# A change to a kernel

A Trainium2 kernel in Tile for eight cores. Each change is traced through the code before it is run; then its result is given, and at the end why.

## The reference

~~~python
import jax, jax.numpy as jnp
from jax import lax
import numpy as np
D_MODEL = 1024
BATCH = 1
SEQ = 1024
DEPTH = 2
N_A_LAYERS = DEPTH // 2
N_B_LAYERS = DEPTH - N_A_LAYERS
CHUNK = 128
GMLP_WIDTH = 2 * D_MODEL
GMLP_GROUPS = 8
N_HEADS = 16
HEAD_DIM = D_MODEL // N_HEADS
D_FF = 4 * D_MODEL
Q_BLOCK = 128
MOD_INIT = 0.5
EPS = 1e-6
kernel_name = "yoco_gmlp_stickbreaking_hybrid"
def _rmsnorm(x, g):
    xf = x.astype(jnp.float32)
    y = xf * lax.rsqrt(jnp.mean(xf * xf, axis=-1, keepdims=True) + EPS)
    return (y * g.astype(jnp.float32)).astype(x.dtype)
def _modulate(h, shift, scale):
    return h * (1 + scale[:, None, :]) + shift[:, None, :]
def _gmlp_mixer(h, w_in, v_norm_g, w_s, b_s, w_out):
    B, S, _ = h.shape
    uv = jax.nn.gelu(h @ w_in, approximate=False)
    u, v = jnp.split(uv, 2, axis=-1)
    v = _rmsnorm(v, v_norm_g)
    n_chunks = S // CHUNK
    v = v.reshape(B, n_chunks, CHUNK, GMLP_GROUPS, GMLP_WIDTH // GMLP_GROUPS)
    w_causal = jnp.tril(w_s)
    z = jnp.einsum("gts,bnsgc->bntgc", w_causal, v) + b_s.T[None, None, :, :, None]
    z = z.reshape(B, S, GMLP_WIDTH)
    return (u * z) @ w_out
def _stick_breaking(q, k, v):
    S = q.shape[2]
    scale = HEAD_DIM ** -0.5
    outs = []
    for blk in range(S // Q_BLOCK):
        t0 = blk * Q_BLOCK
        n_keys = t0 + Q_BLOCK
        qb = q[:, :, t0:n_keys]
        kb = k[:, :, :n_keys]
        vb = v[:, :, :n_keys]
        z = jnp.einsum("bhtd,bhsd->bhts", qb, kb,
                       preferred_element_type=jnp.float32) * scale
        t_pos = t0 + jnp.arange(Q_BLOCK)[:, None]
        s_pos = jnp.arange(n_keys)[None, :]
        causal = s_pos < t_pos
        log_beta = jax.nn.log_sigmoid(z)
        log_keep = jnp.where(causal, jax.nn.log_sigmoid(-z), 0.0)
        between = lax.cumsum(log_keep, axis=3, reverse=True) - log_keep
        weights = jnp.where(causal, jnp.exp(log_beta + between), 0.0)
        outs.append(jnp.einsum("bhts,bhsd->bhtd", weights.astype(vb.dtype), vb))
    return jnp.concatenate(outs, axis=2)
def setup_float32(seed: int = 0) -> dict:
    key = jax.random.key(0)
    ks = jax.random.split(key, 20)
    D = D_MODEL
    W = GMLP_WIDTH
    def nrm(k, shape, s):
        return jax.random.normal(k, shape, jnp.float32) * s
    return {
        "x": nrm(ks[0], (BATCH, SEQ, D), 1.0),
        "c": nrm(ks[1], (BATCH, D), 1.0),
        "mod_w": nrm(ks[2], (DEPTH, D, 6 * D), MOD_INIT * D ** -0.5),
        "mod_b": nrm(ks[3], (DEPTH, 6 * D), 0.02),
        "norm_g": 1.0 + nrm(ks[4], (DEPTH, 2, D), 0.02),
        "mlp_w_up": nrm(ks[5], (DEPTH, D, D_FF), D ** -0.5),
        "mlp_w_down": nrm(ks[6], (DEPTH, D_FF, D), D_FF ** -0.5),
        "a_w_in": nrm(ks[7], (N_A_LAYERS, D, 2 * W), D ** -0.5),
        "a_v_norm_g": 1.0 + nrm(ks[8], (N_A_LAYERS, W), 0.02),
        "a_w_spatial": nrm(ks[9], (N_A_LAYERS, GMLP_GROUPS, CHUNK, CHUNK), CHUNK ** -0.5),
        "a_b_spatial": 1.0 + nrm(ks[10], (N_A_LAYERS, GMLP_GROUPS, CHUNK), 0.02),
        "a_w_out": nrm(ks[11], (N_A_LAYERS, W, D), W ** -0.5),
        "kv_mod_w": nrm(ks[12], (D, 2 * D), MOD_INIT * D ** -0.5),
        "kv_mod_b": nrm(ks[13], (2 * D,), 0.02),
        "kv_norm_g": 1.0 + nrm(ks[14], (D,), 0.02),
        "kv_w": nrm(ks[15], (D, 2 * D), D ** -0.5),
        "k_norm_g": 1.0 + nrm(ks[16], (HEAD_DIM,), 0.02),
        "b_w_q": nrm(ks[17], (N_B_LAYERS, D, D), D ** -0.5),
        "q_norm_g": 1.0 + nrm(ks[18], (N_B_LAYERS, HEAD_DIM), 0.02),
        "b_w_out": nrm(ks[19], (N_B_LAYERS, D, D), D ** -0.5),
    }
def reference_float32(x, c, mod_w, mod_b, norm_g, mlp_w_up, mlp_w_down, a_w_in, a_v_norm_g,
              a_w_spatial, a_b_spatial, a_w_out, kv_mod_w, kv_mod_b, kv_norm_g, kv_w,
              k_norm_g, b_w_q, q_norm_g, b_w_out):
    B, S, D = x.shape
    k_shared = None
    v_shared = None
    for layer in range(DEPTH):
        mod = c @ mod_w[layer] + mod_b[layer]
        sh1, sc1, g1, sh2, sc2, g2 = jnp.split(mod, 6, axis=-1)
        h = _modulate(_rmsnorm(x, norm_g[layer, 0]), sh1, sc1)
        if layer < N_A_LAYERS:
            i = layer
            y = _gmlp_mixer(h, a_w_in[i], a_v_norm_g[i], a_w_spatial[i],
                            a_b_spatial[i], a_w_out[i])
        else:
            j = layer - N_A_LAYERS
            q = (h @ b_w_q[j]).reshape(B, S, N_HEADS, HEAD_DIM)
            q = _rmsnorm(q, q_norm_g[j]).transpose(0, 2, 1, 3)
            o = _stick_breaking(q, k_shared, v_shared)
            y = o.transpose(0, 2, 1, 3).reshape(B, S, D) @ b_w_out[j]
        x = x + g1[:, None, :] * y
        h = _modulate(_rmsnorm(x, norm_g[layer, 1]), sh2, sc2)
        y = jnp.square(jax.nn.relu(h @ mlp_w_up[layer])) @ mlp_w_down[layer]
        x = x + g2[:, None, :] * y
        if layer == N_A_LAYERS - 1:
            kv_shift, kv_scale = jnp.split(c @ kv_mod_w + kv_mod_b, 2, axis=-1)
            hk = _modulate(_rmsnorm(x, kv_norm_g), kv_shift, kv_scale)
            k_all, v_all = jnp.split(hk @ kv_w, 2, axis=-1)
            k_shared = _rmsnorm(k_all.reshape(B, S, N_HEADS, HEAD_DIM),
                                k_norm_g).transpose(0, 2, 1, 3)
            v_shared = v_all.reshape(B, S, N_HEADS, HEAD_DIM).transpose(0, 2, 1, 3)
    return x
_drawn_inputs = setup_float32
def setup_float32(seed=0):
    import zlib
    import numpy as np
    out = dict(_drawn_inputs(seed))
    spreads = {}
    factors = {'norm_g': 2.775,
     'a_v_norm_g': 8.0,
     'a_b_spatial': 7.583,
     'kv_mod_b': 6.496,
     'kv_norm_g': 8.0,
     'k_norm_g': 8.0,
     'q_norm_g': 8.0}
    for name, (base, spread) in spreads.items():
        noise = np.random.default_rng([zlib.crc32(name.encode()), seed]).standard_normal(out[name].shape)
        drawn = base * np.exp(spread * noise) if base else spread * noise
        out[name] = __import__('jax').numpy.asarray(drawn.astype(out[name].dtype))
    for name, factor in factors.items():
        out[name] = (out[name] * factor).astype(out[name].dtype)
    return out
def setup_inputs():
    return {k: jnp.asarray(v).astype(jnp.bfloat16) for k, v in setup_float32(0).items()}
def reference(**inputs):
    out = reference_float32(**{k: v.astype(jnp.float32) for k, v in inputs.items()})
    return jax.tree.map(lambda v: v.astype(jnp.bfloat16), out)
~~~

## The kernel

This version passes the check below.

~~~python
from contextlib import ExitStack
import concourse.bass as bass
from concourse import mybir
from concourse.masks import make_identity
ACT = mybir.ActivationFunctionType
ALU = mybir.AluOpType
ENG = mybir.EngineType
BF = mybir.dt.bfloat16
F16 = mybir.dt.float16
F32 = mybir.dt.float32
G = [list(range(8))]
EPS = 1e-6
ALL8 = ("core_a", "core_b", "hbm")
def input_shard_spec():
    return {
        "mlp_w_up": (None, None, ALL8),
        "mlp_w_down": (None, ALL8, None),
        "a_w_spatial": (None, ALL8, None, None),
        "a_b_spatial": (None, ALL8, None),
        "a_v_norm_g": (None, ALL8),
        "a_w_out": (None, ALL8, None),
        "b_w_q": (None, None, ALL8),
        "b_w_out": (None, ALL8, None),
    }
def kernel(tc, ins, outs):
    nc = tc.nc
    out = outs[0]
    pid = nc.sync.partition_id()
    with ExitStack() as es:
        const = es.enter_context(tc.sbuf_pool(name="const", bufs=1))
        wp = es.enter_context(tc.sbuf_pool(name="wp", bufs=1))
        act = es.enter_context(tc.sbuf_pool(name="act", bufs=2))
        mwp_stack = ExitStack()
        mwp = mwp_stack.enter_context(tc.sbuf_pool(name="mwp", bufs=1))
        pp = es.enter_context(tc.psum_pool(name="pp", bufs=4))
        pa = es.enter_context(tc.psum_pool(name="pa", bufs=2))
        def dep(inst, on, sync):
            kind = mybir.DependencyClass.Sync if sync else mybir.DependencyClass.NoSync
            tc.add_manual_dep(inst.ins, on.ins.name,
                              mybir.DependencyInfo(kind, mybir.DependencyReason.DATA), reason="order")
        def rows128(ap):
            return ap.rearrange("(k p) -> k p", p=128)
        def kp(ap):
            return ap.rearrange("(k p) c -> p k c", p=128)
        mw, modb = {}, {}
        def load_mod(i, src, bsrc, n, off, gate=None, pool=mwp, tag=None):
            mw[i] = pool.tile([128, 8, 128 * n], BF, name=f"mw{i}", tag=tag or f"mw{i}")
            modb[i] = const.tile([8, 128], BF, name=f"modb{i}")
            d = nc.sync.dma_start(out=mw[i][:], in_=kp(src)[:, :, bass.ds(pid * (128 * n) + off, 128 * n)])
            if gate is not None:
                dep(d, gate, True)
            nc.sync.dma_start(out=modb[i][0:n, :], in_=rows128(bsrc[bass.ds(pid * (128 * n) + off, 128 * n)]))
        cvec = const.tile([8, 128], BF, name="cvec")
        vec = const.tile([34, 128], BF, name="vec")
        vec2 = const.tile([32, 128], BF, name="vec2")
        xrow = act.tile([128, 4, 1024], BF, name="xrow", tag="hk", bufs=1)
        xr = const.tile([128, 1024], BF, name="xr")
        w_in = wp.tile([128, 8, 512], BF, name="w_in")
        w_in_d = kp(ins["a_w_in"][0, :, :])
        ws = const.tile([128, 128], BF, name="ws")
        bsp = const.tile([128, 128], BF, name="bsp")
        def load_x(eng, n):
            eng.dma_start(out=xrow[:, 2 * n:2 * n + 2, :],
                          in_=ins["x"][0, 256 * n:256 * n + 256, :].rearrange("(n p) d -> p n d", p=128))
        nc.scalar.dma_start(out=cvec[:], in_=rows128(ins["c"][0, :]))
        load_x(nc.scalar, 0)
        nc.scalar.dma_start(out=vec[32:34, :], in_=rows128(ins["a_v_norm_g"][0, :]))
        nc.scalar.dma_start(out=vec[0:32, :], in_=rows128(ins["norm_g"][:, :, :].flatten()))
        nc.vector.memset(vec2[:], 0.0)
        up, dn = {}, {}
        wqkv = wo = None
        for l in range(1):
            up[l] = wp.tile([128, 8, 512], BF, name=f"up{l}")
            dn[l] = wp.tile([128, 4, 1024], BF, name=f"dn{l}")
        w_out = wp.tile([128, 2, 1024], BF, name="w_out")
        def load_up(l, gate):
            if l == 1:
                up[l] = wp.tile([128, 8, 512], BF, name=f"up{l}")
            dep(nc.sync.dma_start(out=up[l][:], in_=kp(ins["mlp_w_up"][l, :, :])), gate, True)
        def load_dn(l, gate):
            if l == 1:
                dn[l] = wp.tile([128, 4, 1024], BF, name=f"dn{l}")
            dep(nc.sync.dma_start(out=dn[l][:], in_=kp(ins["mlp_w_down"][l, :, :])), gate, True)
        def load_qkv(gate):
            nonlocal wqkv, wo
            t = wp.tile([128, 4096], BF, name="wqkvo", tag="w_in")
            w = wqkv = t[:, 0:3072].rearrange("p (k c) -> p k c", k=8)
            wo = t[:, 3072:4096]
            dep(nc.sync.dma_start(out=w[:, :, 256:384], in_=kp(ins["b_w_q"][0, :, :])), gate, True)
            kvd = kp(ins["kv_w"][:, :])
            for s in range(2):
                nc.sync.dma_start(out=w[:, :, 128 * s:128 * s + 128],
                                  in_=kvd[:, :, bass.ds(pid * 128 + 1024 * s, 128)])
            nc.sync.dma_start(out=wo, in_=ins["b_w_out"][0, :, :])
        ident = const.tile([128, 128], BF, name="ident")
        make_identity(nc, ident[:])
        ident16 = const.tile([128, 128], F16, name="ident16")
        onesD = const.tile([128, 128], BF, name="onesD")
        nc.vector.memset(onesD[:], 1.0 / 1024)
        bones = const.tile([128, 128], BF, name="bones")
        nc.vector.memset(bones[:], 0.0)
        for e in range(2):
            nc.vector.memset(bones[64 * e:64 * e + 64, 64 * e:64 * e + 64], 1.0 / 64)
        def mask(name, dt, op, fill, base, cm):
            t = const.tile([128, 128], dt, name=name)
            nc.gpsimd.memset(t[:], 0.0 if fill else 1.0)
            nc.gpsimd.affine_select(out=t[:], in_=t[:], compare_op=op, fill=fill, base=base,
                                    pattern=[[-cm, 128]], channel_multiplier=cm)
            return t
        tri = mask("tri", BF, ALU.is_ge, 0.0, 0, 1)
        tric = mask("tric", BF, ALU.is_gt, 0.0, 0, -1)
        keepb = mask("keepb", BF, ALU.is_gt, 0.0, 0, -1)
        keep = mask("keep", F16, ALU.is_gt, 0.0, 0, -1)
        nc.gpsimd.tensor_copy(ident16[:], ident[:])
        epsb = const.tile([128, 1], F32, name="epsb")
        nc.vector.memset(epsb[:], EPS)
        mhalf = const.tile([128, 4], F32, name="mhalf")
        nc.gpsimd.memset(mhalf[:], -0.5)
        def ps_mm(dtype=F32, shape=(128, 512)):
            return pp.tile(list(shape), dtype, name="mm")
        def ps_az(dtype=F32, shape=(128, 512)):
            return pa.tile(list(shape), dtype, name="az", bufs=3)
        chain = [None]
        def exchange(dst, src, stream, **word):
            reducing = "reduce" in word
            with tc.collective(replica_groups=G, shared_outs=[dst], shared_ins=[src] if reducing else [],
                               sems=1, stream=stream) as cc:
                inc = cc.remote_dma_broadcast_einops(dst, src, remote_sem=cc.sems[0], **word)
                cc.wait_inc(cc.sems[0], inc, acquire=[dst], acquire_for_writing=[src] if reducing else [])
            if chain[0] is not None:
                dep(cc.last_trigger, chain[0], False)
                if reducing:
                    for ready in cc.barrier_signals:
                        tc.add_manual_dep(ready, chain[0].ins.name,
                                          mybir.DependencyInfo(mybir.DependencyClass.NoSync,
                                                               mybir.DependencyReason.DATA), reason="order")
            chain[0] = cc.last_trigger
            return cc.last_trigger
        def allgather(dst, src, stream):
            return exchange(dst, src, stream, repeat="R p f -> S p R f")
        def rscatter(dst, src, stream):
            return exchange(dst, src, stream, reduce="R p (S a) f -> S p (a f)", op=ALU.add, sizes={"S": 8})
        def alltoall(dst, src, stream):
            return exchange(dst, src, stream, rearrange="R p S f -> S p R f")
        gemv_last = [None, None]
        def gemv(*groups):
            tot = sum(n for _, n in groups)
            i0 = groups[0][0]
            ps = ps_az(F32, (128, 8))
            o = 0
            for i, n in groups:
                for b in range(n):
                    for k in range(8):
                        nc.tensor.matmul(ps[:, o + b:o + b + 1], mw[i][:, k, 128 * b:128 * b + 128], cT[:, k:k + 1],
                                         start=(k == 0), stop=False)
                    nc.tensor.matmul(ps[:, o + b:o + b + 1], modb[i][0:n, :], ident[0:n, b:b + 1],
                                     start=False, stop=True)
                o += n
            return gather_vectors(ps, groups, tot, i0)
        def gather_vectors(ps, groups, tot, i0):
            mine = const.tile([128, tot], F32, name=f"mm_{i0}")
            gemv_last[0] = nc.vector.tensor_copy(mine[:], ps[:, 0:tot])
            every = const.tile([128, 8, tot], F32, name=f"me_{i0}")
            gemv_last[1] = allgather(every[:], mine[:], "s")
            def vectors():
                res, o = [], 0
                for i, n in groups:
                    if len(groups) == 1:
                        flat = every[:].rearrange("p r b -> p (r b)")
                    else:
                        t = const.tile([128, 8, n], F32, name=f"mv_{i}")
                        nc.vector.tensor_copy(t[:], every[:, :, o:o + n])
                        flat = t[:].rearrange("p r b -> p (r b)")
                    res += [flat[:, 8 * v:8 * v + 8] for v in range(n)]
                    o += n
                return res
            return vectors
        c32 = const.tile([128, 8, 32], BF, name="c32")
        nc.vector.memset(c32[:], 0.0)
        sel = const.tile([128, 1], BF, name="sel")
        nc.vector.memset(sel[:], 0.0)
        for j in range(4):
            nc.vector.memset(sel[32 * j:32 * j + 1, :], 1.0)
        def gemv_rows(*groups):
            hls = []
            for i, n in groups:
                ps = ps_az()
                for kk in range(2):
                    for j in range(4):
                        nc.tensor.matmul(ps[32 * j:32 * j + 32, 0:128 * n], c32[:, 4 * kk + j, :], mw[i][:, 4 * kk + j, :],
                                         start=(kk == 0), stop=(kk == 1), skip_group_check=True)
                hl = act.tile([128, 2, 512], BF, name="mhl", tag="relu")
                nc.scalar.copy(hl[:, 0, 0:128 * n], ps[:, 0:128 * n])
                nc.vector.tensor_tensor(hl[:, 1, 0:128 * n], ps[:, 0:128 * n], hl[:, 0, 0:128 * n], ALU.subtract)
                hls.append(hl)
            def columns():
                tot = sum(n for _, n in groups)
                i0 = groups[0][0]
                ps = ps_az(F32, (128, 8))
                o = 0
                for (i, n), hl in zip(groups, hls):
                    for b in range(n):
                        for m in range(2):
                            nc.tensor.matmul(ps[:, o + b:o + b + 1], hl[:, m, 128 * b:128 * b + 128], sel[:],
                                             start=(m == 0), stop=False)
                        nc.tensor.matmul(ps[:, o + b:o + b + 1], modb[i][0:n, :], ident[0:n, b:b + 1],
                                         start=False, stop=True)
                    o += n
                return gather_vectors(ps, groups, tot, i0)
            return columns
        def scaled(dst_name, sc, g):
            a = const.tile([128, 8], F32, name=dst_name)
            nc.vector.scalar_tensor_tensor(a[:], sc, 1.0, g, ALU.add, ALU.mult)
            return a[:]
        xT = []
        pending = {0: [], 1: []}
        def absorb(h, count=8):
            todo, pending[h] = pending[h][:count], pending[h][count:]
            for kind, t, k0, nk in todo:
                x = xT[h][:, k0:k0 + nk, :].rearrange("p k f -> p (k f)")
                if kind == "fold":
                    nc.vector.tensor_tensor(x, x, t, ALU.add)
                else:
                    ps = ps_mm()
                    for r in range(8):
                        nc.tensor.matmul(ps[:, 0:64 * nk], ident[:], t[:, r, :], start=(r == 0), stop=(r == 7))
                    nc.vector.tensor_tensor(x, x, ps[:, 0:64 * nk], ALU.add)
        def rsqrt_act(dst, src, scale):
            nc.scalar.activation(dst, src, ACT.Ln, scale=scale, bias=epsb[:])
            nc.scalar.activation(dst, dst, ACT.Exp, scale=-0.5)
        def lnexp():
            nc.scalar.preload_act_table_set("natural_log_exp_and_others")
        nst = {}
        def norm_a(h, a=None):
            absorb(h)
            sq = act.tile([128, 8, 64], BF, name="nsq", bufs=1)
            nc.scalar.activation(sq[:], xT[h][:], ACT.Square)
            xa = None
            if a is not None:
                xa = act.tile([128, 8, 64], F32, name="nxa", bufs=1)
                nc.vector.tensor_tensor(xa[:], xT[h][:], a.unsqueeze(2).to_broadcast([128, 8, 64]), ALU.mult)
            nst[h] = sq, xa
        def norm_b(h, s=None, split=False):
            sq, xa = nst[h]
            ps = ps_mm(F32, (128, 64))
            for k in range(8):
                nc.tensor.matmul(ps[:], onesD[:], sq[:, k, :], start=(k == 0), stop=(k == 7))
            rstd = act.tile([128, 64], F32, name="nrstd")
            rsqrt_act(rstd[:], ps[:], 1.0)
            own = act.tile([128, 8, 64], BF, name="nown")
            every = act.tile([128, 8, 512], BF, name="nall")
            step = 4 if split else 8
            rb = rstd[:].unsqueeze(1).to_broadcast([128, step, 64])
            for k in range(0, 8, step):
                ks = slice(k, k + step)
                if s is None:
                    nc.vector.tensor_tensor(own[:, ks, :], xT[h][:, ks, :], rb, ALU.mult)
                else:
                    nc.vector.tensor_tensor(xa[:, ks, :], xa[:, ks, :], rb, ALU.mult)
                    nc.vector.tensor_tensor(own[:, ks, :], xa[:, ks, :],
                                            s[:, ks].unsqueeze(2).to_broadcast([128, step, 64]), ALU.add)
                trig = allgather(every[:, :, 64 * k:64 * k + 64 * step], own[:, ks, :].rearrange("p k f -> p (k f)"),
                                 "CDEF"[2 * h + k // 4] if split else "AB"[h])
            return every, trig
        cnt = [0]
        def evict_scaled(dst, ps, g, on_act=True):
            cnt[0] += 1
            if on_act:
                return nc.scalar.activation(dst, ps, ACT.Copy, scale=g)
            return nc.vector.tensor_scalar(dst, ps, g, None, ALU.mult)
        def rf(t):
            return t.rearrange("p (r f) -> p r f", r=8)
        def project(h, lhs, rhss, gate, pieces=(8,), a2a=False, hooks={}, streams=None,
                    on_act=True, split_last=False):
            n = len(rhss)
            last, k0, p = None, 0, 0
            if not isinstance(a2a, tuple):
                a2a = (a2a,) * len(pieces)
            part = act.tile([128, 4096], BF, name="part")
            if any(a2a):
                recv = act.tile([128, 4096], BF, name="recv", tag="hT", bufs=1)
            def piece(t, k0, nk):
                return t[:, 512 * k0:512 * (k0 + nk)].rearrange("p (s f) -> p s f", s=8)
            lead = {1: 1, 2: 3, 4: 2}[n]
            tiles8 = {}
            def matmuls(k, i0, i1):
                if split_last and k == 7:
                    tiles8[k] = ps_mm(F32, (128, 256)), ps_mm(F32, (128, 256))
                    for c in range(2):
                        for i in range(n):
                            nc.tensor.matmul(tiles8[k][c][:], lhs(i, k), rhss[i][:, 256 * c:256 * c + 256],
                                             start=(i == 0), stop=(i == n - 1))
                    return
                if i0 == 0:
                    tiles8[k] = ps_mm()
                for i in range(i0, i1):
                    nc.tensor.matmul(tiles8[k][:], lhs(i, k), rhss[i], start=(i == 0), stop=(i == n - 1))
            for k in range(8):
                if lead == 1:
                    matmuls(k, 0, n)
                elif k < lead:
                    for kk in range(lead if k == 0 else 0):
                        matmuls(kk, 0, n - 1)
                    matmuls(k, n - 1, n)
                else:
                    matmuls(k, 0, n)
                ps = tiles8.pop(k)
                nk, kk = pieces[p], k - k0
                src = piece(part, k0, nk)
                dst, g = src[:, :, 64 * kk:64 * kk + 64], gate[:, k:k + 1]
                if split_last and k == 7:
                    quarters = [q[:].rearrange("p (r f) -> p r f", r=4) for q in ps]
                    nc.vector.tensor_scalar(dst[:, 0:4, :], quarters[0], g, None, ALU.mult)
                    nc.scalar.activation(dst[:, 4:8, :], quarters[1], ACT.Copy, scale=g)
                else:
                    evict_scaled(dst, rf(ps[:]), g, k in on_act if isinstance(on_act, tuple) else on_act and cnt[0] % 2 == 0)
                if kk == nk - 1:
                    stream = streams[p] if streams else "AB"[h]
                    if a2a[p]:
                        red = piece(recv, k0, nk)
                        last = alltoall(red, src, stream)
                    else:
                        red = act.tile([128, 64 * nk], BF, name=f"red{nk}")[:]
                        last = rscatter(red, src, stream)
                    pending[h].append(("a2a" if a2a[p] else "fold", red, k0, nk))
                    k0, p = k + 1, p + 1
                if k in hooks:
                    hooks[k]()
            return last
        def mlp(h, l, every, gate, hooks={}, **kw):
            hid = act.tile([128, 4, 512], BF, name="hid")
            for i in range(4):
                ps = ps_mm()
                for k in range(8):
                    nc.tensor.matmul(rf(ps[:]), up[l][:, k, 128 * i:128 * i + 128],
                                     every[:, :, 64 * k:64 * k + 64], start=(k == 0), stop=(k == 7))
                    if ("up", i, k) in hooks:
                        hooks["up", i, k]()
                r = act.tile([128, 512], F32, name="relu")
                nc.scalar.activation(r[:], ps[:], ACT.Relu)
                nc.vector.tensor_tensor(hid[:, i, :], r[:], r[:], ALU.mult)
                if ("up", i) in hooks:
                    hooks["up", i]()
            return project(h, lambda i, k: dn[l][:, i, 128 * k:128 * k + 128], [hid[:, i, :] for i in range(4)],
                           gate, hooks=hooks, **kw)
        gs = {}
        def gmlp_v(h, hT, hooks={}, ks=range(8)):
            vg = mwp.tile([128, 4, 256], BF, name="vg", bufs=2)
            vss = mwp.tile([128, 4], F32, name="vss", bufs=2)
            for n2 in range(2):
                ps = ps_mm()
                for n in (2 * n2, 2 * n2 + 1):
                    o = ps[:, 256 * (n % 2):256 * (n % 2) + 256]
                    for k in ks:
                        nc.tensor.matmul(o, hT[:, k, 128 * n:128 * n + 128], w_in[:, k, 256:512],
                                         start=(k == ks[0]), stop=(k == ks[-1]))
                    if n in hooks:
                        hooks[n]()
                nc.scalar.activation(vg[:, 2 * n2:2 * n2 + 2, :].rearrange("p a b -> p (a b)"), ps[:], ACT.Gelu)
                for n in (2 * n2, 2 * n2 + 1):
                    sq = mwp.tile([128, 256], BF, name="vsq", bufs=2)
                    if n % 2:
                        nc.scalar.activation(sq[:], vg[:, n, :], ACT.Square, accum_out=vss[:, n:n + 1])
                    else:
                        nc.vector.scalar_tensor_tensor(sq[:], vg[:, n, :], 1.0, vg[:, n, :], ALU.mult, ALU.mult,
                                                       accum_out=vss[:, n:n + 1])
            vse = mwp.tile([128, 8, 4], F32, name="vse", bufs=2)
            trig = allgather(vse[:], vss[:], "s")
            gs[h] = dict(vg=vg, vse=vse, hT=hT, u=mwp.tile([128, 2, 512], BF, name="u", bufs=2),
                         uz=mwp.tile([128, 2, 512], BF, name="uz", bufs=2))
            return trig
        def gmlp_u(h, i, hook=None):
            g = gs[h]
            ps = ps_mm()
            for k in range(8):
                nc.tensor.matmul(ps[:], w_in[:, k, 128 * i:128 * i + 128], g["hT"][:, k, :],
                                 start=(k == 0), stop=(k == 7))
                if k == 3 and hook:
                    hook()
            nc.scalar.activation(g["u"][:, i, :], ps[:], ACT.Gelu)
        def gmlp_s(h):
            g = gs[h]
            vr = mwp.tile([128, 4], F32, name="vr", bufs=2)
            nc.vector.tensor_reduce(vr[:], g["vse"][:].rearrange("p r n -> p n r"), mybir.AxisListType.X, ALU.add)
            nc.gpsimd.tensor_scalar(vr[:], vr[:], 2048 * EPS, None, ALU.add)
            nc.gpsimd.tensor_tensor(vr[:], vr[:], mhalf[:], ALU.pow)
            g["vr"] = vr
            g["wsn"] = mwp.tile([128, 4, 128], BF, name="wsn", bufs=2)
        def gmlp_w(h):
            g = gs[h]
            wsn, vr = g["wsn"], g["vr"]
            for n in range(4):
                nc.vector.tensor_scalar(wsn[:, n, :], wsT[:], vr[:, n:n + 1], 2048 ** 0.5, ALU.mult, ALU.mult)
        def gmlp_z(h, i):
            g = gs[h]
            wsn = g["wsn"]
            if True:
                ps = ps_az()
                for n in range(4):
                    nc.tensor.matmul(ps[:, 128 * n:128 * n + 128], g["vg"][:, n, 128 * i:128 * i + 128],
                                     wsn[:, n, :], start=True, stop=True)
                z = mwp.tile([128, 4, 128], BF, name="zg", bufs=2)
                nc.vector.scalar_tensor_tensor(z[:], ps[:].rearrange("p (n t) -> p n t", n=4),
                                               vecs[:, 32 + i:33 + i],
                                               bsp[:].unsqueeze(1).to_broadcast([128, 4, 128]),
                                               ALU.mult, ALU.add)
                nc.vector.tensor_tensor(g["uz"][:, i, :], z[:].rearrange("p n t -> p (n t)"), g["u"][:, i, :], ALU.mult)
        def gmlp_out(h, **kw):
            uz = gs[h]["uz"]
            return project(h, lambda i, k: w_out[:, i, 128 * k:128 * k + 128], [uz[:, i, :] for i in range(2)],
                           g1_0, **kw)
        qT = const.tile([128, 1024], BF, name="qT")
        kT = const.tile([128, 1024], BF, name="kT")
        vT = const.tile([128, 1032], F32, name="vT")
        dv = const.tile([128, 8, 128], F16, name="dv")
        rk = const.tile([128, 8, 2], F32, name="rk")
        nc.gpsimd.memset(vT[:, 0:8], 0.0)
        gqk = sh1_1 = sc1_1 = g1_1 = sh2_1 = sc2_1 = g2_1 = kv_sh = kv_sc = a1_1 = a2_1 = akv = None
        bqkv = const.tile([128, 3], F32, name="bqkv")
        hl = const.tile([128, 2, 8, 2], BF, name="hl")
        def fold_bias():
            for i, s in enumerate((kv_sh, sh1_1)):
                nc.vector.tensor_copy(hl[:, i, :, 0], s)
                nc.vector.tensor_tensor(hl[:, i, :, 1], s, hl[:, i, :, 0], ALU.subtract)
        def fold_modulation(k):
            if k == 3:
                shift_biases()
            scale_weights(2 * k - 6, 2 * k - 4)
        def shift_biases():
            ps = ps_mm(F32, (128, 3, 2))
            for i in range(3):
                for k in range(8):
                    nc.tensor.matmul(ps[:, i, :], wqkv[:, k, 128 * i:128 * i + 128], hl[:, i // 2, k, :],
                                     start=(k == 0), stop=(k == 7))
            nc.vector.tensor_reduce(bqkv[:], ps[:], mybir.AxisListType.X, ALU.add)
        def scale_weights(k0, k1):
            for k in range(k0, k1):
                nc.scalar.activation(wqkv[:, k, 256:384], wqkv[:, k, 256:384], ACT.Copy, scale=a1_1[:, k:k + 1])
                nc.vector.tensor_scalar(wqkv[:, k, 0:256], wqkv[:, k, 0:256], akv[:, k:k + 1], None, ALU.mult)
        def qkv_proj(i, ps, e, k0, k1):
            for k in range(k0, k1):
                nc.tensor.matmul(rf(ps[:]), wqkv[:, k, 128 * i:128 * i + 128], e[:, :, 64 * k:64 * k + 64],
                                 start=(k == 0), stop=(k == 7))
        def square(ps, i):
            sq = act.tile([128, 512], BF, name="qsq")
            nc.scalar.activation(sq[:], ps[:], ACT.Square, bias=bqkv[:, i:i + 1])
            return sq
        def qk(h, e, mid=None):
            pq = ps_mm()
            for k in range(0, 8, 2):
                qkv_proj(2, pq, e, k, k + 2)
                yield 1
            sq = square(pq, 2)
            ps = ps_mm()
            qkv_proj(0, ps, e, 0, 3)
            yield 1
            ss = ps_az()
            nc.tensor.matmul(ss[:], bones[:], sq[:], start=True, stop=True)
            rs = act.tile([128, 512], F32, name="qrs", bufs=1)
            nc.scalar.activation(rs[:], ss[:], ACT.Ln, bias=epsb[:])
            nc.scalar.activation(rs[:], rs[:], ACT.Exp, scale=-0.5)
            qkv_proj(0, ps, e, 3, 5)
            yield 1
            qkv_proj(0, ps, e, 5, 8)
            yield 1
            sqk = square(ps, 0)
            if mid:
                mid()
            nc.vector.scalar_tensor_tensor(qT[:, 512 * h:512 * h + 512], pq[:], bqkv[:, 2:3], rs[:], ALU.add, ALU.mult)
            nc.vector.tensor_scalar(kT[:, 512 * h:512 * h + 512], ps[:], bqkv[:, 0:1], gqk[:], ALU.add, ALU.mult)
            yield 1
            ks = ps_az(F32, (128, 8))
            for n in range(4):
                nc.tensor.matmul(ks[:, 2 * n:2 * n + 2], sqk[:, 128 * n:128 * n + 128], bones[:, 0:128:64],
                                 start=True, stop=True)
            rsqrt_act(rk[:, 4 * h:4 * h + 4, :].rearrange("p a b -> p (a b)"), ks[:], 1.0)
        def v(h, e):
            pv = ps_mm()
            for k in range(0, 8, 2):
                qkv_proj(1, pv, e, k, k + 2)
                yield 1
            o = 8 + 512 * h
            nc.vector.tensor_scalar(vT[:, o:o + 512], pv[:], bqkv[:, 1:2], None, ALU.add)
            d = act.tile([128, 512], F16, name="dvT", bufs=1)
            nc.vector.tensor_tensor(d[:], vT[:, o - 1:o + 511], vT[:, o:o + 512], ALU.subtract)
            yield 1
            pt = ps_mm(F16, (128, 4, 128))
            for n in range(4):
                nc.tensor.transpose(pt[:, n, :], d[:, 128 * n:128 * n + 128], ident16[:])
            nc.vector.tensor_copy(dv[:, 4 * h:4 * h + 4, :], pt[:])
        sps = {}
        def tiles(h):
            nj = 4 * h + 4
            return [(e, j, max(0, (j - 4 * h) * 128), j >= 4 * h) for j in range(nj - 1, -1, -1) for e in range(2)]
        def softplus(h):
            for e in range(2):
                sps[e] = mwp.tile([128, 8, 512], BF, name=f"sp{e}", tag=("mw1", "sp1")[e])
            for e, j, c0, diag in tiles(h):
                z = ps_az()
                nc.tensor.matmul(z[:, c0:512], kT[64 * e:64 * e + 64, 128 * j:128 * j + 128],
                                 qT[64 * e:64 * e + 64, 512 * h + c0:512 * h + 512], start=True, stop=True)
                nc.scalar.activation(sps[e][:, j, c0:512], z[:, c0:512], ACT.Softplus, scale=rk[:, j, e:e + 1])
                if diag:
                    d = sps[e][:, j, c0:c0 + 128]
                    nc.vector.tensor_tensor(d, d, keepb[:], ALU.mult)
                yield 1
        def sticks(h):
            nj = 4 * h + 4
            order = tiles(h)
            po = pa.tile([128, 512], F32, name="ao", bufs=1)
            acc = [ps_az() for e in range(2)]
            wts = {}
            def av(e, j, c0, diag):
                nc.tensor.matmul(po[64 * e:64 * e + 64, c0:512], dv[:, j, 64 * e:64 * e + 64],
                                 wts.pop((e, j))[:, c0:512],
                                 start=(j == nj - 1), stop=(j == 0), skip_group_check=True)
            for n, (e, j, c0, diag) in enumerate(order):
                if n >= 2:
                    cp = order[n - 2][2]
                    nc.tensor.matmul(acc[e][:, cp:512], tric[:], sps[e][:, j + 1, cp:512], start=False, stop=False,
                                     skip_group_check=True)
                nc.tensor.matmul(acc[e][:, c0:512], tri[:], sps[e][:, j, c0:512], start=(j == nj - 1), stop=(j == 0),
                                 skip_group_check=True)
                wt = act.tile([128, 512], F16, name="wt", bufs=4)
                nc.scalar.activation(wt[:, c0:512], acc[e][:, c0:512], ACT.Exp, scale=-1.0)
                if diag:
                    nc.vector.tensor_tensor(wt[:, c0:c0 + 128], wt[:, c0:c0 + 128], keep[:], ALU.mult)
                wts[e, j] = wt
                if n >= 3 and e == 1:
                    av(*order[n - 3])
                    av(*order[n - 2])
                yield 1
            av(*order[-2])
            av(*order[-1])
            oT = act.tile([128, 512], BF, name="oT")
            nc.vector.tensor_tensor(oT[:], po[:], vT[:, 512 * h + 7:512 * h + 519], ALU.add)
            hold["oT", h] = oT
        def attn_out(h, **kw):
            oT = hold["oT", h]
            return project(h, lambda i, k: wo[:, 128 * k:128 * k + 128], [oT[:]], g1_1, **kw)
        def run(g, n=1000):
            for _ in range(n):
                if next(g, 0) == 0:
                    return
        def final_a(h, k0, nk):
            absorb(h, 1)
            xb = act.tile([128, 8, 64], BF, name="xb")[:, 0:nk, :]
            nc.vector.tensor_copy(xb, xT[h][:, k0:k0 + nk, :])
            for k in range(k0, k0 + nk, 4):
                hold["xb", h, k] = xb[:, k - k0:k - k0 + 4, :]
        def final_b(h, streams, pools):
            pss = []
            for k0 in (0, 4):
                xb = hold["xb", h, k0]
                ps = ps_az(BF, (64, 512))
                for k in range(4):
                    nc.tensor.transpose(ps[:, 128 * k:128 * k + 128], xb[:, k, :], ident[:])
                pss.append(ps)
            for i, (ps, stream, (pool, tag)) in enumerate(zip(pss, streams, pools)):
                rows = act.tile([64, 512], BF, name="rows")
                if i == 0:
                    nc.scalar.copy(rows[:], ps[:])
                else:
                    nc.vector.tensor_copy(rows[:], ps[:])
                fin = pool.tile([64, 8, 512], BF, name="fin", tag=tag, bufs=1)
                allgather(fin[:], rows[:], stream)
                nc.sync.dma_start(
                    out=out[0, 512 * h:512 * h + 512, 512 * i:512 * i + 512].rearrange("(r f) d -> f r d", f=64),
                    in_=fin[:])
        def split_residual(h):
            hi = act.tile([128, 8, 64], BF, name="xhi", tag="nsq", bufs=1)
            nc.vector.tensor_copy(hi[:], xT[h][:])
            lo = act.tile([128, 8, 64], BF, name="xlo", tag="xb")
            nc.vector.tensor_tensor(lo[:], xT[h][:], hi[:], ALU.subtract)
            hold["hl", h] = hi, lo
            hold["fin", h] = act.tile([64, 4, 8, 256], BF, name="fin1", tag="hk", bufs=1)
        def final_piece(h, p, stream):
            kind, t, k0, nk = pending[h].pop(0)
            hi, lo = hold["hl", h]
            ps = [ps_az(F32, (128, 128)) for c in range(nk)]
            parts = [t] if kind == "fold" else [t[:, r, :] for r in range(8)]
            n = len(parts) + 2
            for i in range(n):
                for c in range(nk):
                    lhs = (hi, lo)[i][:, k0 + c, :] if i < 2 else parts[i - 2][:, 64 * c:64 * c + 64]
                    nc.tensor.matmul(ps[c][64 * c:64 * c + 64, :], lhs, ident[:], start=(i == 0), stop=(i == n - 1),
                                     skip_group_check=True)
            rows = act.tile([64, 128 * nk], BF, name=f"rows{nk}", bufs=4)
            nc.vector.tensor_copy(rows[:, 0:128], ps[0][0:64, :])
            if nk == 2:
                nc.scalar.copy(rows[:, 128:256], ps[1][64:128, :])
            fin = hold["fin", h][:, k0 // 2, :, 128 * (k0 % 2):128 * (k0 % 2) + 128 * nk]
            allgather(fin, rows[:], stream)
            if nk == 2 or k0 % 2:
                k0 -= k0 % 2
                nc.sync.dma_start(
                    out=out[0, 512 * h:512 * h + 512, 128 * k0:128 * k0 + 256].rearrange("(r f) d -> f r d", f=64),
                    in_=hold["fin", h][:, k0 // 2, :, :])
        with tc.manual_schedule(engines={ENG.PE, ENG.Activation, ENG.DVE, ENG.SP}):
            hold = {}
            lnexp()
            load_mod(0, ins["mod_w"][0, :, :], ins["mod_b"][0, :], 2, 0)
            load_x(nc.sync, 1)
            nc.sync.dma_start(out=w_in[:, :, 256:512], in_=w_in_d[:, :, bass.ds(pid * 256 + 2048, 256)])
            ones = const.tile([128, 512], BF, name="ones")
            nc.vector.memset(ones[:], 1.0)
            def warm_up(n):
                warm = pa.tile([128, 512], F32, name="ao", bufs=1)
                for _ in range(n):
                    nc.tensor.matmul(warm[:], onesD[:], ones[:], start=True, stop=True)
            warm_up(4)
            cps = ps_az(BF, (128, 64))
            nc.tensor.transpose(cps[:, 0:8], cvec[:], ident[0:8, 0:8])
            cT = const.tile([128, 8], BF, name="cT")
            nc.vector.tensor_copy(cT[:], cps[:, 0:8])
            nc.vector.tensor_copy(c32[:, :, 0], cT[:])
            xss = const.tile([128, 4], F32, name="xss")
            xrs = const.tile([128, 4], F32, name="xrs")
            xps = [[ps_mm(BF, (128, 4, 256)) for _ in range(2)] for m in range(2)]
            def row_square(m):
                for n in (2 * m, 2 * m + 1):
                    sq = mwp.tile([128, 1024], BF, name="xsq", tag="zg", bufs=2)
                    if n % 2 == 0:
                        nc.scalar.activation(sq[:], xrow[:, n, :], ACT.Square, accum_out=xss[:, n:n + 1])
                    else:
                        nc.vector.scalar_tensor_tensor(sq[:], xrow[:, n, :], 1.0, xrow[:, n, :], ALU.mult, ALU.mult,
                                                       accum_out=xss[:, n:n + 1])
                rsqrt_act(xrs[:, 2 * m:2 * m + 2], xss[:, 2 * m:2 * m + 2], 1.0 / 1024)
            def row_scale(m):
                for n in (2 * m, 2 * m + 1):
                    nc.vector.tensor_scalar(xrow[:, n, :], xrow[:, n, :], xrs[:, n:n + 1], None, ALU.mult)
            def row_transpose(m):
                for n in (2 * m, 2 * m + 1):
                    for k in range(8):
                        nc.tensor.transpose(xps[m][k // 4][:, k % 4, 128 * (n % 2):128 * (n % 2) + 128],
                                            xrow[:, n, 128 * k:128 * k + 128], ident[:])
            def row_modulate(m, k, on_act):
                src, dst = xps[m][k // 4][:, k % 4, :], hT0[:, k, 256 * m:256 * m + 256]
                if on_act:
                    nc.scalar.activation(dst, src, ACT.Identity, bias=sh1_0[:, k:k + 1], scale=a1_0[:, k:k + 1])
                else:
                    nc.vector.tensor_scalar(dst, src, a1_0[:, k:k + 1], sh1_0[:, k:k + 1], ALU.mult, ALU.add)
            warm_up(7)
            row_square(0)
            row_scale(0)
            mod0 = gemv((0, 2))
            gate = gemv_last[0]
            for h in (1, 0):
                d = nc.sync.dma_start(out=xr[64 * h:64 * h + 64, :],
                                      in_=ins["x"][0, bass.ds(pid * 64 + 512 * h, 64), :])
                if h == 1:
                    dep(d, gate, True)
            nc.sync.dma_start(out=w_in[:, :, 0:256], in_=w_in_d[:, :, bass.ds(pid * 256, 256)])
            nc.sync.dma_start(out=ws[:], in_=ins["a_w_spatial"][0, 0, :, :])
            nc.sync.dma_start(out=bsp[:], in_=ins["a_b_spatial"][0, 0, :].partition_broadcast(128))
            load_mod(1, ins["mod_w"][0, :, :], ins["mod_b"][0, :], 4, 2048)
            nc.sync.dma_start(out=w_out[:], in_=kp(ins["a_w_out"][0, :, :]))
            nc.sync.dma_start(out=vec2[0:8, :], in_=rows128(ins["kv_norm_g"][:]))
            for e in range(2):
                nc.sync.dma_start(out=vec2[10:11, 64 * e:64 * e + 64], in_=ins["k_norm_g"][:].unsqueeze(0))
                nc.sync.dma_start(out=vec2[11:12, 64 * e:64 * e + 64], in_=ins["q_norm_g"][:, :])
            vps = ps_az(BF, (128, 34))
            nc.tensor.transpose(vps[:], vec[:], ident[0:34, 0:34])
            vecs = const.tile([128, 34], F32, name="vecs")
            nc.vector.tensor_copy(vecs[:], vps[:])
            def ng(l, i):
                o = (2 * l + i) * 8
                return vecs[:, o:o + 8]
            row_transpose(0)
            warm_up(5)
            row_square(1)
            sh1_0, sc1_0 = mod0()
            a1_0 = scaled("a1_0", sc1_0, ng(0, 0))
            hT0 = act.tile([128, 8, 512], BF, name="hT", bufs=1)
            for k in (0, 1, 4, 5, 6, 7):
                row_modulate(0, k, k > 3)
            row_scale(1)
            for k in (2, 3):
                row_modulate(0, k, False)
            for h in range(2):
                t = const.tile([128, 8, 64], F32, name=f"xT{h}")
                xT.append(t)
            rps = ps_az(BF, (128, 8, 128))
            def second_rows():
                for k in range(8):
                    nc.tensor.transpose(rps[:, k, :], xr[:, 128 * k:128 * k + 128], ident[:])
                nc.scalar.copy(xT[1][:], rps[:, :, 64:128])
                norm_a(1, a1_0)
                row_transpose(1)
                for k in range(8):
                    row_modulate(1, k, k > 3)
            def first_exchange():
                hold["x1"], t = norm_b(1, sh1_0)
                nc.vector.tensor_copy(xT[0][:], rps[:, :, 0:64])
            vt0 = gmlp_v(0, hT0, {0: second_rows, 1: first_exchange}, (0, 1, 4, 5, 6, 7, 2, 3))
            wps = ps_az(BF, (128, 128))
            nc.tensor.transpose(wps[:], ws[:], ident[:])
            wsT = const.tile([128, 128], BF, name="wsT")
            nc.vector.tensor_copy(wsT[:], wps[:])
            nc.gpsimd.affine_select(out=wsT[:], in_=wsT[:], compare_op=ALU.is_ge, fill=0.0, base=0,
                                    pattern=[[1, 128]], channel_multiplier=-1)
            mod1 = gemv_rows((1, 4))
            gmlp_u(0, 0)
            def finish1():
                hold["mod1"] = mod1()
                load_up(0, gemv_last[1])
            gmlp_u(0, 1, finish1)
            x1 = hold["x1"]
            hT1 = act.tile([128, 8, 512], BF, name="hk", bufs=1)
            for k in range(8):
                nc.vector.tensor_copy(rf(hT1[:, k, :]), x1[:, :, 64 * k:64 * k + 64])
            gmlp_s(0)
            gmlp_w(0)
            vt1 = gmlp_v(1, hT1, {2: lambda: gmlp_z(0, 0), 3: lambda: gmlp_z(0, 1)})
            load_dn(0, vt1)
            g1_0, sh2_0, sc2_0, g2_0 = hold["mod1"]()
            a2_0 = scaled("a2_0", sc2_0, ng(0, 1))
            p0 = gmlp_out(0, pieces=(4, 2, 2), a2a=True, streams="AGH", hooks={4: lambda: gmlp_s(1)})
            load_mod(2, ins["mod_w"][1, :, :], ins["mod_b"][1, :], 3, 0, gate=p0, pool=wp, tag="up1")
            load_mod(4, ins["mod_w"][1, :, :], ins["mod_b"][1, :], 3, 3072, pool=wp, tag="dn1")
            gmlp_w(1)
            gmlp_u(1, 0)
            gmlp_z(1, 0)
            gmlp_u(1, 1)
            gmlp_z(1, 1)
            absorb(0, 2)
            lnexp()
            norm_a(0, a2_0)
            def m0():
                hold["m0"], t = norm_b(0, sh2_0, split=True)
            t = gmlp_out(1, hooks={0: m0}, on_act=(0, 2, 3, 5, 6))
            def start2():
                hold["mod2"] = gemv_rows((2, 3), (4, 3))
            def finish2():
                hold["mod2"] = hold["mod2"]()
            def start3():
                hold["mod3"] = gemv_rows((3, 2))
            def finish3():
                hold["mod3"] = hold["mod3"]()
            load_mod(3, ins["kv_mod_w"][:, :], ins["kv_mod_b"][:], 2, 0, gate=t, tag="mw0")
            load_qkv(t)
            def n1():
                hold["m1"], t = norm_b(1, sh2_0)
                load_up(1, t)
            p0 = mlp(0, 0, hold["m0"], g2_0, hooks={("up", 0): start2, ("up", 1, 6): finish2, ("up", 3): lambda: norm_a(1, a2_0), 1: n1, 4: start3, 6: finish3}, pieces=(4, 4), streams="KL")
            load_dn(1, p0)
            def q0():
                hold["q0"], t = norm_b(0)
            def vectors1():
                nonlocal gqk, sh1_1, sc1_1, g1_1, sh2_1, sc2_1, g2_1, kv_sh, kv_sc, a1_1, a2_1, akv
                sh1_1, sc1_1, g1_1, sh2_1, sc2_1, g2_1 = hold["mod2"]()
                kv_sh, kv_sc = hold["mod3"]()
                a1_1 = scaled("a1_1", sc1_1, ng(1, 0))
                a2_1 = scaled("a2_1", sc2_1, ng(1, 1))
                vps2 = ps_az(BF, (128, 32))
                nc.tensor.transpose(vps2[:], vec2[:], ident[0:32, 0:32])
                vecs2 = const.tile([128, 32], F32, name="vecs2")
                nc.vector.tensor_copy(vecs2[:], vps2[:])
                gqk = const.tile([128, 1], F32, name="gqk")
                nc.vector.scalar_tensor_tensor(gqk[:], vecs2[:, 10:11], 0.125, vecs2[:, 11:12], ALU.mult, ALU.mult)
                akv = scaled("akv", kv_sc, vecs2[:, 0:8])
                fold_bias()
            mlp(1, 0, hold["m1"], g2_0, hooks={("up", 3): lambda: norm_a(0), 1: q0, 2: vectors1,
                       **{k: (lambda k=k: fold_modulation(k)) for k in (3, 4, 5, 6)}},
                     pieces=(4, 2, 2), a2a=(False, True, True), streams="BIJ", split_last=True)
            g = qk(0, hold["q0"])
            run(g, 4)
            absorb(1, 2)
            run(g, 1)
            norm_a(1)
            run(g, 2)
            hold["q1"], _ = norm_b(1, split=True)
            vg0 = v(0, hold["q0"])
            run(g, 1)
            run(vg0, 2)
            run(g)
            nc.scalar.preload_act_table_set("softplus")
            sg = softplus(0)
            run(vg0, 1)
            run(sg, 2)
            run(vg0, 2)
            st, g, vg1 = sticks(0), qk(1, hold["q1"]), v(1, hold["q1"])
            for _ in range(3):
                run(sg, 2)
                run(g, 1)
            run(sg)
            run(g, 2)
            run(vg0)
            lnexp()
            run(st, 2)
            for _ in range(3):
                run(g, 1)
                run(st, 1)
            for _ in range(2):
                run(vg1, 1)
                run(st, 1)
            run(g)
            run(st, 1)
            run(vg1, 1)
            run(st)
            nc.scalar.preload_act_table_set("softplus")
            sg = softplus(1)
            run(vg1, 1)
            run(sg, 2)
            warm_up(3)
            def fill(k):
                run(sg, 1 if k < 3 else 2)
                if k > 3:
                    warm_up(1)
            attn_out(0, pieces=(4, 4), a2a=(False, True), streams="GH", on_act=False, hooks={k: (lambda k=k: fill(k)) for k in range(8)})
            run(vg1, 1)
            run(sg)
            lnexp()
            warm_up(4)
            sg = sticks(1)
            run(sg, 2)
            run(vg1)
            run(sg, 5)
            norm_a(0, a2_1)
            run(sg, 1)
            hold["m0"], t = norm_b(0, sh2_1, split=True)
            run(sg)
            def m1n():
                hold["m1"], t = norm_b(1, sh2_1)
            mlp(0, 1, hold["m0"], g2_1, hooks={("up", 0, 4): lambda: attn_out(1, pieces=(4, 4), a2a=(False, True), streams="GH"),
                                                    ("up", 3): lambda: norm_a(1, a2_1), 1: m1n})
            def last(p):
                return lambda: final_piece(1, p, "WXYZ"[p])
            mlp(1, 1, hold["m1"], g2_1,
                hooks={("up", 0): lambda: split_residual(1), ("up", 2): lambda: final_a(0, 0, 8),
                       ("up", 3): lambda: final_b(0, "ST", ((wp, "up0"), (wp, "dn0"))),
                       5: last(0), 7: last(1)},
                pieces=(2, 2, 2, 2), a2a=True, streams="UVPQ", split_last=True)
            last(2)()
            last(3)()
        mwp_stack.close()
~~~

## The check

Each version is built for the chip and then run in the instruction-level simulator with its race detector on. The run must end, and the outputs must be finite and agree with the reference within bounds. A version can fail by a data race, a semaphore race, a deadlock, NaN or inf, wrong values, a read of memory that it has not written, or a refusal by the build. The simulator fills memory that was never written with NaN and refuses most reads of bytes that still belong to an earlier tile. Tile gives a tile its slot at its first write; tiles of one tag take their slots in the order in which the code first writes them, while other ready work may be reordered; a deadlock over slots is found when the kernel is built.

## Change 1, to the kernel above

~~~diff
--- before.py
+++ after.py
@@ -823,7 +823,8 @@
             def m1n():
                 hold["m1"], t = norm_b(1, sh2_1)
             mlp(0, 1, hold["m0"], g2_1, hooks={("up", 0, 4): lambda: attn_out(1, pieces=(4, 4), a2a=(False, True), streams="GH"),
-                                                    ("up", 3): lambda: norm_a(1, a2_1), 1: m1n})
+                                                    ("up", 3): lambda: norm_a(1, a2_1), 1: m1n},
+                pieces=(4, 4), streams="KL")
             def last(p):
                 return lambda: final_piece(1, p, "WXYZ"[p])
             mlp(1, 1, hold["m1"], g2_1,
~~~

### Trace

1. The diff has one hunk, on the layer-1 call `mlp(0, 1, hold["m0"], g2_1, ...)`. It adds `pieces=(4, 4)` and `streams="KL"`, which pass through `**kw` into `project`. Before it, the defaults gave `pieces=(8,)`, stream "A" and one tile `red8`. After it there are two reduce-scatters on "K" and "L", two tiles of tag `red4`, and two entries in `pending[0]` where there was one. PSUM use, matmuls and `part` are unchanged.

2. Loop of `project` for h=0, n=4, `lead`=2. `a2a` becomes `(False, False)`, so no `recv` is made.
 - k=0: p=0, nk=4, kk=0; `src = piece(part, 0, 4)` covers columns 0..2047 viewed as [128, 8, 256], and dst is `[:, :, 0:64]`.
 - k=3: kk=3 == nk-1, so `rscatter` goes from that region to `red4` [128, 256] on "K"; `("fold", red, 0, 4)` is appended, k0=4, p=1.
 - k=4: kk=0, and src is columns 2048..4095.
 - k=7: a second `red4` on "L", with `("fold", red, 4, 4)` appended.

 Shapes agree: 8 ranks × 256 in, 256 out. The two `part` regions are disjoint, so writing the second while the first is being sent touches no shared byte.

3. Can the `red4` slots jam? Tag `red4` has the pool's two buffers. Its first writes come in this order: mlp(0,0) twice, mlp(1,0) once, attn_out(0) once, attn_out(1) once, then the two new ones. The sixth takes the slot of attn_out(0)'s fold, which `norm_a(0, a2_1)` reads before this mlp starts. The seventh takes the slot of attn_out(1)'s fold, issued by hook ("up", 0, 4) and read by `norm_a(1, a2_1)` at ("up", 3), ahead of any projection. Both releases precede the new writes in program order, so no slot cycle appears.

4. Streams: are "K" and "L" in use by something else at that time? Their only other printed use is `mlp(0, 0, ..., streams="KL")` in layer 0. Those folds were absorbed by `norm_a(0)` in the mlp(1,0) hook, long before. Triggers are also strung by `dep(cc.last_trigger, chain[0], False)`. Hook 1 (`m1n`) issues its gather at k=1, ahead of the k=3 exchange, in the same order on each core. How streams are built inside the collective is not printed; nothing shown conflicts.

5. Who consumes the two pending entries? The state of `pending[0]` at entry: attn_out(0) with `pieces=(4, 4), a2a=(False, True)` left two, and `norm_a(0, a2_1)` calls `absorb(h)` with count=8, so it is empty. After the changed mlp it holds `[fold k0=0 nk=4, fold k0=4 nk=4]`.
 The next consumer for h=0 is `final_a(0, 0, 8)` at hook ("up", 2) of mlp(1,1). Its first line is `absorb(h, 1)`. In `absorb`, `todo = pending[h][:1]` and the rest is kept. Only `xT[0][:, 0:4, :]` receives its sum.

6. Is the second entry picked up later? After `final_a`, `final_b(0, ...)` only transposes `hold["xb", 0, 0]` and `hold["xb", 0, 4]`. The remaining `absorb` calls come earlier, and `final_piece` and `split_residual` are called with h=1 and pop `pending[1]`. So the second fold is never read. Formerly, one entry with nk=8 made `absorb(h, 1)` sufficient.

7. What is written out: `nc.vector.tensor_copy(xb, xT[h][:, k0:k0 + nk, :])` with k0=0, nk=8 copies all eight feature blocks. Blocks 4..7 are initialised and finite, holding the residual after attention but without `g2_1 * y`. `final_b` with i=1 sends them to output columns 512..1023 of rows 0..511. The missing term is not small: norm gains near 2.8 make the squared-ReLU activations several units wide, and a gate near 0.5 leaves a contribution of order units per element.

8. Does the unread `red4` tile cause anything earlier? It is written by the exchange, whose `cc.wait_inc` still acquires it, and no later `red4` needs its slot. No NaN and no unwritten bytes are read, since `xT[0]` is fully written. Nothing printed makes an unread tile a build refusal.

9. Weighing: slots, shapes and streams close. The lost fold is certain on every schedule, because the list slicing happens as the kernel is built. The forecast is a run that ends with finite outputs, in which a quarter of the result (rows 0..511, columns 512..1023) lacks the last MLP's contribution and disagrees with the reference.

Verdict before the run: it gives wrong values (chance of passing: 2 in 100).

### Result

The version gave wrong values.

~~~text
AssertionError: relative error 2.244419e-01 > 2e-2
assert 0.2244418666567318 < 0.02
~~~

## Trying a fix

Steps 5 and 6 found this fault: the error 2.244419e-01 against the bound 2e-2 is the second fold left in `pending[0]`, since `absorb(h, 1)` in `final_a` takes one entry. A repair must absorb both; the call in `final_a`, whose only caller is the h=0 hook, is the place.

~~~diff
--- before.py
+++ after.py
@@ -544,5 +544,5 @@
                     return
         def final_a(h, k0, nk):
-            absorb(h, 1)
+            absorb(h, 2)
             xb = act.tile([128, 8, 64], BF, name="xb")[:, 0:nk, :]
             nc.vector.tensor_copy(xb, xT[h][:, k0:k0 + nk, :])
~~~

With count 2, `absorb` adds blocks 0..3 and then 4..7 from the two `red4` tiles before `xb` is copied, so all output columns carry the last MLP's term. Both entries are folds, so no PSUM tile or matmul is added. The new risk is a fault of streams "K" and "L" or of the `red4` slots that the value error hid; both tiles now have readers, and no later write needs their slots, so this weighs little. Chance of passing: 93 in 100.

The patched version passed the check.

The run confirms that the values now agree within the bounds and that streams "K" and "L" and the `red4` slots raise no complaint; the patched version was not run on a chip. The patch cures the fault and gives up no part of the change. The ("up", 2) hook of `mlp(1, 1, ...)` could instead call `absorb(0, 1)` before `final_a(0, 0, 8)`, which was not tried.

## Why change 1 failed

The deciding rule comes from the code: `todo, pending[h] = pending[h][:count], pending[h][count:]` slices a Python list while the kernel is built, so an entry left there emits no add. Before the change, the default `pieces=(8,)` left exactly one entry with nk=8, and a count of 1 drained it. A chip would be given the same program without the add, and its output would be wrong too (not run).

The trace in hindsight. The forecast was right, by the real cause. Steps 5 and 6 decided it. Step 5 holds. Step 6 is right that the second fold is never read, but one clause of it is false: `split_residual` pops nothing. It only reads `xT[h]` and sets up tiles; `final_piece` alone pops `pending[1]`. Both are called with h=1, so `pending[0]` is untouched either way. Recounted: seven `red4` first writes in step 3, 8 × 256 columns per piece in step 2 and a quarter of the output in step 9 all hold.

Step 4 left the making of streams open and step 8 the build's view of an unread tile, both on lines not printed; the failing run reached the comparison, so neither stopped it, and the patched version passed with the same streams. Step 7's "order units per element" was an estimate from input scales; the message gives only the overall relative error. No second fault showed.

To carry over. When a change splits one exchange into several pieces, count the entries it queues and check that the later consumers, each with its own count as in `absorb(h, 1)`, together drain every entry before the sum is needed. One consumer may leave entries behind if a later one still takes them in time.
